# A change to a kernel

A Trainium2 kernel in Tile. Each change is traced through the code before it is run; then its result is given, and at the end why.

## The inputs

From the reference program:

~~~python
D_MODEL = 1024
BATCH = 1
SEQ = 256
DEPTH = 2
CHUNK = 64
Q_BLOCK = 128
NORM_EPS = 1e-6
NEG_INF = -1e30
N_EVEN = (DEPTH + 1) // 2
N_ODD = DEPTH // 2
RWKV_HEAD_DIM = 64
RWKV_WIDTH = D_MODEL // 2
RWKV_HEADS = RWKV_WIDTH // RWKV_HEAD_DIM
DECAY_LORA = 64
ICLR_LORA = 64
GATE_LORA = 160
RWKV_GN_EPS = 1e-5 * RWKV_HEAD_DIM
RWKV_SPLITS = (RWKV_WIDTH, 2 * RWKV_WIDTH, 3 * RWKV_WIDTH,
               3 * RWKV_WIDTH + DECAY_LORA, 3 * RWKV_WIDTH + DECAY_LORA + ICLR_LORA)
RWKV_COLS = 3 * RWKV_WIDTH + DECAY_LORA + ICLR_LORA + GATE_LORA
S5_WIDTH = D_MODEL - RWKV_WIDTH
S5_GROUP = 16
S5_GROUPS = S5_WIDTH // S5_GROUP
S5_STATE = 64
S5_DT_MIN = 1e-3
S5_DT_MAX = 1e-1
IN_COLS = RWKV_COLS + S5_WIDTH
MIX_WIDTH = RWKV_WIDTH + S5_WIDTH
DIFF_HEAD_DIM = 64
DIFF_V_DIM = 2 * DIFF_HEAD_DIM
DIFF_HEADS = D_MODEL // DIFF_V_DIM
DIFF_WIDTH = DIFF_HEADS * DIFF_V_DIM
MEM_LEN = 256
MEM_HEADS = 4
MEM_HEAD_DIM = D_MODEL // MEM_HEADS
D_FF = 2816
N_EXPERTS = 8
TOP_K = 2
def setup_inputs(seed=0):
    out = dict(first_inputs(seed))
    for name, value in second_inputs(seed + 1).items():
        if name != "x":
            out[name + "_2"] = value
    return out
def setup_inputs(seed=0):
    import zlib
    import numpy as np
    out = dict(_drawn_inputs(seed))
    spreads = {}
    factors = {'norm_xattn': 4.273,
     'norm_mem': 4.042,
     'xa_q_gain': 4.222,
     'xa_k_gain': 3.902,
     'rw_k_k': 8.0,
     's5_lam_re': 64.0,
     's5_b_glu': 2.932,
     'da_lam_q1': 4.105,
     'norm1_g_2': 5.443,
     'q_norm_g_2': 48.912,
     'k_norm_g_2': 44.296,
     'sg_norm_g_2': 64.0,
     'norm2_g_2': 21.605,
     'moe_b_router': 4.763,
     'sg_b_2': 8.0}
    for name, (base, spread) in spreads.items():
        noise = np.random.default_rng([zlib.crc32(name.encode()), seed]).standard_normal(out[name].shape)
        drawn = base * np.exp(spread * noise) if base else spread * noise
        out[name] = jnp.asarray(drawn.astype(out[name].dtype))
    for name, factor in factors.items():
        out[name] = (out[name] * factor).astype(out[name].dtype)
    return out
~~~

## The kernel

This version passes the check below. Parts that the changes do not touch are left out, as marked.

~~~python
import math
from contextlib import ExitStack
import numpy as np
import concourse.bass as bass
import concourse.tile as tile
from concourse import mybir
from concourse.masks import make_identity
F32 = mybir.dt.float32
F32R = mybir.dt.float32r
I32 = mybir.dt.int32
U32 = mybir.dt.uint32
AF = mybir.ActivationFunctionType
ALU = mybir.AluOpType
AX = mybir.AxisListType.X
PSUM = bass.MemoryType.PSUM
EPS = 1e-6
NEG = -1e30
PHASES = ["mix0", "xa0", "ff0", "mix1", "xa1", "ff1", "b0", "bf0", "b1", "bf1"]
JB = 2
LX = 2
LD = 3
LB = 3
LM = 3
SD = 2
RQ = 9
RQ2 = 4
SC = 0
GC = 3
RB = 2
XI, XP = 8, ('A', None)
KV_ORD = ((0, 1, 2, 3), (0, 2, 1, 3))
R0 = 2
R1 = 2
NE = 6
NP = 2
NR = 1
NM = 1
ZN = 2
# ... lines 39 to 44 stand in the diff
def s_tiles(blocks):
    a = np.stack(blocks).reshape(len(blocks) // 2, 2, 8, 128, 128)
    return np.ascontiguousarray(a.transpose(0, 3, 1, 2, 4)).reshape(-1, 128, 2048)
def m_tiles(w):
    n = w.shape[1] // 512
    k = w.shape[0] // 512
    a = w.reshape(k, 4, 128, n, 512).transpose(3, 0, 2, 1, 4)
    return np.ascontiguousarray(a).reshape(n * k, 128, 2048)
def d_tiles(w):
    a = w.reshape(-1, 2, 128, 1024).transpose(0, 2, 1, 3)
    return np.ascontiguousarray(a).reshape(-1, 128, 2048)
def col_blocks(w):
    return [w[:, i:i + 128] for i in range(0, w.shape[1], 128)]
def tok(a):
    return np.ascontiguousarray(a.reshape(2, 128, -1).transpose(1, 0, 2))
def layout(I, phases):
    A = {}
    cols, off = [], {}
    def col(name, v):
        v = np.asarray(v, np.float32).reshape(-1, 128).T
        off[name] = (sum(c.shape[1] for c in cols), v.shape[1])
        cols.append(v)
    def dup(v):
        return np.concatenate([v, v])
    A["x"] = tok(I["x"][0])
    A["mem"] = tok(I["mem"][0])
    for l in range(2):
        for n in ("norm_mix", "norm_xattn", "norm_mem", "norm_ffn"):
            col(n + str(l), I[n][l])
        for n in ("xa_q_gain", "xa_k_gain"):
            col(n + str(l), I[n][l])
    for l in range(2):
        A["w_kv%d" % l] = m_tiles(I["xa_w_kv"][l])
        A["w_q%d" % l] = m_tiles(I["xa_w_q"][l])
        A["w_o%d" % l] = d_tiles(I["xa_w_o"][l])
    g, u = col_blocks(I["ff_w_gate"][0]), col_blocks(I["ff_w_up"][0])
    A["w_ffu"] = s_tiles([b for p in zip(g, u) for b in p])
    A["w_ffd"] = d_tiles(I["ff_w_down"][0])
# ... lines 83 to 140 left out
    cs = np.concatenate([np.cos(ar), np.cos(ar), np.cos(ac), np.cos(ac)], 1)
    sn = np.concatenate([-np.sin(ar), np.sin(ar), -np.sin(ac), np.sin(ac)], 1)
    A["rope"] = np.concatenate([tok(cs), tok(sn)], 2).astype(np.float32)
    def swap(v):
        return v.reshape(2, 2, 16)[:, ::-1].reshape(64)
    for l in range(2):
        col("norm1_" + str(l), I["norm1_g_2"][l])
        col("norm2_" + str(l), I["norm2_g_2"][l])
        col("sg_b" + str(l), I["sg_b_2"][l])
        for i in range(3):
            col("conv%d_%d" % (l, i), I["conv_w_2"][l, i])
            col("fconv%d_%d" % (l, i), I["ffn_conv_w_2"][l, i])
        qg, kg = I["q_norm_g_2"][l], I["k_norm_g_2"][l]
        A["rows%d" % l] = np.ascontiguousarray(np.broadcast_to(
            np.concatenate([qg, swap(qg), kg, swap(kg), I["sg_norm_g_2"][l]]), (128, 512)))
        A["sgw%d" % l] = np.ascontiguousarray(I["sg_w_2"][l].transpose(2, 0, 1)).reshape(128, 512)
        A["w_in%d" % l] = m_tiles(I["w_in_2"][l])
        A["w_out%d" % l] = d_tiles(I["w_out_2"][l])
        up = col_blocks(I["ffn_w_up_2"][l])
        A["w_bfu%d" % l] = s_tiles([b for p in zip(up[:22], up[22:]) for b in p])
        A["w_bfd%d" % l] = d_tiles(I["ffn_w_down_2"][l])
    mt = []
    for e in range(8):
        g, u = m_tiles(I["moe_w_gate"][0, e]), m_tiles(I["moe_w_up"][0, e])
        d = d_tiles(I["moe_w_down"][0, e])
        mt.append(np.concatenate([np.stack([a.reshape(7, 2, 128, 2048) for a in (g, u, d)], 1).reshape(42, 128, 2048)]))
    A["w_moe"] = np.concatenate(mt)
    A["w_router"] = np.ascontiguousarray(I["moe_w_router"][0].reshape(8, 128, 8).transpose(1, 0, 2)).reshape(128, 64)
    A["b_router"] = np.ascontiguousarray(np.broadcast_to(I["moe_b_router"][0], (128, 8)))
    A["tri"] = np.triu(np.ones((128, 128), np.float32), 1)
    A["cols"] = np.ascontiguousarray(np.concatenate(cols, 1))
    return A, off
class Rows(list):
    pass
def build(tc, dram, off, out, phases):
    nc = tc.nc
    ctx = ExitStack()
# ... lines 178 to 184 stand in the diff
    V, S, G, T = nc.vector, nc.scalar, nc.gpsimd, nc.tensor
    def psA(shape=(128, 512), tag=None):
        nonlocal ps_i
        ps_i += 1
        return pp.tile(list(shape), F32, tag=tag or "AD"[ps_i % 2], name="psA", bufs=2)
    def psB(shape=(128, 512)):
        return pp.tile(list(shape), F32, tag="B", name="psB", bufs=2)
    def psC(shape=(128, 512)):
        return pp.tile(list(shape), F32, tag="C", name="psC", bufs=2)
    h = cp.tile([128, 2, 1024], F32, name="h")
    ht = [h[:, t] for t in range(2)]
    for n in range(2):
        for t in range(2):
            nc.sync.dma_start(h[:, t, n * 512:n * 512 + 512], dram("x")[:, t, n * 512:n * 512 + 512])
    cols = cp.tile([128, dram("cols").shape[1]], F32, name="cols")
    S.dma_start(cols, dram("cols"))
    def col(name, i=0):
        o, n = off[name]
        return cols[:, o + i:o + i + 1]
    def colr(name):
        o, n = off[name]
        return cols[:, o:o + n]
    ident = cp.tile([128, 128], F32, name="ident")
    make_identity(nc, ident)
# ... lines 209 to 214 stand in the diff
        src = src if len(src.shape) == 2 else src.rearrange("a p c -> (a p) c")
        h2 = []
        for j in range(2):
            s = slice(j * 1024, j * 1024 + 1024)
            r = s
            if j == 0 or rawc == 1024:
                raw_i += 1
                m = raw_i % (nraw + RQ + RQ2)
                q, b = (wp, nraw) if not rq or m >= RQ + RQ2 else (rq[0], RQ) if m < RQ else (rq[1], RQ2)
                raw = q.tile([128, rawc], F32, tag="raw", name="raw", bufs=b)
                nc.sync.dma_start(raw, src if rawc == 2048 else src[:, s])
            if rawc == 1024:
# ... lines 227 to 234 stand in the diff
            return hi[:, o % 1024:o % 1024 + n], lo[:, o % 1024:o % 1024 + n]
        return cut
    def drive(*gens, bg=iter(()), slow=iter(()), every=1):
        nonlocal rounds
        gens = list(gens)
        while gens:
            for g in list(gens):
                try:
                    next(g)
                except StopIteration:
                    gens.remove(g)
            rounds += 1
            if rounds % every == 0:
                next(slow, None)
            if pace is None:
                next(bg, None)
            else:
                with tc.issue_after(pace.ins):
                    next(bg, None)
    def every(g, n):
        while True:
            for _ in range(n):
                next(g, None)
            yield
    def every_n(g, n):
        i = 0
        for _ in g:
            i += 1
            if i % n == 0:
                yield
    def idle(n):
        for _ in range(n):
            yield
    def chain(*fns):
        for f in fns:
            yield from f
    def mm3(ps, ah, al, bh, bl, st, sp):
        T.matmul(ps, ah, bh, start=st, stop=False)
        T.matmul(ps, ah, bl, start=False, stop=False)
        T.matmul(ps, al, bh, start=False, stop=sp)
    def rsqrt(x, n, eng=None, pool=None):
# ... lines 276 to 280 left out
        V.tensor_scalar(t.bitcast(I32), x.bitcast(I32), 1, None, op0=ALU.logical_shift_right)
        V.tensor_scalar(y.bitcast(I32), t.bitcast(I32), -1.0, 1597463007.0, op0=ALU.mult, op1=ALU.add)
        V.tensor_scalar(xm, x, -0.5, None, op0=ALU.mult)
        for _ in range(3):
            eng.tensor_tensor(t, xm, y, op=ALU.mult)
            eng.tensor_tensor(t, t, y, op=ALU.mult)
            eng.scalar_tensor_tensor(y, t, 1.5, y, op0=ALU.add, op1=ALU.mult)
        return y
    def rms_of(ss, n, count, eps):
        x = ap.tile([128, n], F32, tag="rs_in%d" % n, name="rs_in", bufs=2)
        V.tensor_scalar(x, ss, 1.0 / count, eps, op0=ALU.mult, op1=ALU.add)
        return rsqrt(x, n)
    def rms_fold(ss, n, count, eps, rm):
        x = ap.tile([128, 2, n], F32, tag="rs_in%d" % (2 * n), name="rs_in", bufs=2)
        r2 = ap.tile([128, 2], F32, tag="r2", name="r2", bufs=2)
        V.scalar_tensor_tensor(r2, rm.y, 1.0 / count, rm.y, op0=ALU.mult, op1=ALU.mult)
        V.tensor_tensor(x, ss, r2[:, :, None].to_broadcast([128, 2, n]), op=ALU.mult)
        x2 = x.rearrange("p t n -> p (t n)")
        V.tensor_scalar(x2, x2, eps, None, op0=ALU.add)
        y = rsqrt(x2, 2 * n)
        z = ap.tile([128, 2, n], F32, tag="rf%d" % n, name="rf", bufs=2)
        V.tensor_tensor(z, y.rearrange("p (t n) -> p t n", t=2), rm.y[:, :, None].to_broadcast([128, 2, n]), op=ALU.mult)
        return z
    def split(hi, lo, src, scale=None):
        if scale is None:
            i = S.copy(hi, src)
            V.tensor_sub(lo, src, hi.bitcast(F32))
        else:
            i = S.activation(hi, src, AF.Copy, scale=scale)
            V.scalar_tensor_tensor(lo, src, scale, hi.bitcast(F32), op0=ALU.mult, op1=ALU.subtract)
        return i
    def norm_new(gain, tag="C", xp=None):
        p = xp or np_
        if gain == "norm_ffn1":
            wr = ap.tile([128, 8, 8], F32, name="wr")
            S.dma_start(wr, dram("w_router").rearrange("p (k e) -> p k e", k=8))
            G.tensor_tensor(wr, wr, colr(gain)[:, :, None].to_broadcast([128, 8, 8]), op=ALU.mult)
            return (p.tile([128, 2, 1024], F32R, tag="xTh", name="hnh", bufs=1),
                    p.tile([128, 2, 1024], F32R, tag="xTl", name="hnl", bufs=1),
                    np_.tile([128, 4, 2], F32, tag="ss", name="ss", bufs=2), gain, tag,
                    wr, [psB() for _ in range(2)])
        return (p.tile([128, 8, 256], F32R, tag="xTh", name="xTh", bufs=1),
# ... lines 323 to 328 stand in the diff
        for a in range(4):
            k = 4 * n + a
            tr = T.transpose(ps[:, a], x[t][:, k * 128:(k + 1) * 128], ident)
# ... lines 332 to 338 stand in the diff
        else:
            for a in range(4):
                k = 4 * n + a
                sp = split(hi[:, k, ts], lo[:, k, ts], ps[:, a], col(gain, k))
        jp, w = junk_at or (ap, 512)
        for i in range(512 // w):
            j = jp.tile([128, w], F32, tag="junk", name="junk", bufs=JB if jp is ap else 1)
            c = n * 512 + i * w
            S.activation(j, x[t][:, c:c + w], AF.Square, accum_out=ss[:, c // w, t:t + 1])
        if gain == "norm_ffn1":
            c = slice(n * 512, n * 512 + 512)
            split(hi[:, t, c], lo[:, t, c], x[t][:, c])
        return tr
    def norm_end(nm):
        hi, lo, ss, gain, tag = nm[:5]
        n = 1024 // (junk_at or (ap, 512))[1]
        while n > 1:
            n //= 2
            V.tensor_tensor(ss[:, :n], ss[:, :n], ss[:, n:2 * n], op=ALU.add)
        x = np_.tile([128, 2], F32, tag="rs_in", name="rs_in", bufs=2)
        V.tensor_scalar(x, ss[:, 0], 1.0 / 1024, EPS, op0=ALU.mult, op1=ALU.add)
        y = rsqrt(x, 2, pool=np_)
        rm = Rows(y[:, t:t + 1] for t in range(2))
        rm.y = y
        return (hi, lo, rm) + ((nm[6],) if gain == "norm_ffn1" else ())
    def norm_T(x, gain, tag="C", xp=None):
        nonlocal ready
        if x is ht and ready is not None:
            r, ready = ready, None
            return r
        nm = norm_new(gain, tag, xp)
        for n in range(2):
            for t in range(2):
                norm_part(nm, x, n, t)
        return norm_end(nm)
    def bcast_row(r, pool, o=None):
        if o is None:
            o = pool.tile([128, 256], F32, name="rrow")
        ps = psC((128, 2, 128))
# ... lines 378 to 381 left out
        S.copy(o, ps.rearrange("p a b -> p (a b)"))
        return o
    def proj_M(xh, xl, name, c, tag=None):
        ps = [psA(tag=tag) for _ in range(2)]
        for j in range(2):
            w = wt(name, 2 * c + j)
# ... lines 388 to 400 left out
    def down_acc(y, xh, xl, name, i, first, last):
        w = wt(name, i)
        for kk in range(2):
            k = 2 * i + kk
            for n in range(2):
                for t in range(2):
                    ts = slice(t * 128, t * 128 + 128)
                    mm3(y[t][n], xh(k)[:, ts], xl(k)[:, ts], *w(kk * 1024 + n * 512, 512),
                        k == 2 * first, k == 2 * last + 1)
    def down_last(y, xh, xl, name, tiles):
        nonlocal ready
        w = [wt(name, j) for j in tiles]
        nm = norm_new(nxt) if nxt else None
        tr = []
        for g, (n, t) in enumerate(((0, 0), (0, 1), (1, 0), (1, 1))):
            s = slice(n * 512, n * 512 + 512)
            ts = slice(t * 128, t * 128 + 128)
            with tc.issue_after(tr[g - 2].ins) if nm and g >= 2 else ExitStack():
# ... lines 419 to 429 left out
    def out_proj(xh, xl, name, last=2, order=(0, 1, 2, 3)):
        y = [[psA(tag=g) for _ in range(2)] for g in "AD"]
# ... lines 432 to 435 left out
    def mem_kv(l, tag, st, xp=None):
        m = [wp.tile([128, 1024], F32, tag="raw", name="mem", bufs=nraw) for _ in range(2)] if rawc == 1024 else None
        if m is None:
            m2 = wp.tile([128, 2, 1024], F32, tag="raw", name="mem", bufs=nraw)
# ... lines 440 to 462 left out
        for c in KV_ORD[l]:
            ps = [psA(tag=tag) for _ in range(2)]
            for j in range(2):
                w = wt("w_kv%d" % l, 2 * c + j)
# ... lines 467 to 480 left out
            kn = [st.tile([128, 512], F32, tag="kn", name="kn", bufs=2) for _ in range(2)]
            for t in range(2):
                S.copy(kn[t], ps[t])
# ... lines 484 to 486 left out
    def open_kv(l):
        mem_ctx[l] = ExitStack()
        mem_pools[l] = mem_ctx[l].enter_context(
            tc.tile_pool(name="kv%d" % l, bufs=1, side="right", reuse_waits="tile"))
    def head_norm(src, rm, nh, d, st=None):
        ss = ap.tile([128, 2, nh], F32, tag="hn%d" % nh, name="hn", bufs=2)
        for t in range(2):
# ... lines 494 to 497 left out
            if nh <= 2:
                for a in range(nh):
                    jj = j if st is not None else j[:, a * d:(a + 1) * d]
                    x = src[t][:, a * d:(a + 1) * d]
                    S.activation(jj, x, AF.Square, accum_out=ss[:, t, a:a + 1])
# ... lines 503 to 507 left out
    def xattn(l):
# ... lines 509 to 512 left out
        def attn(c):
            ps = yield from proj_M(xh, xl, "w_q%d" % l, c)
            q = ap.tile([128, 2, 512], F32, tag="q", name="q", bufs=2)
            for t in range(2):
                S.copy(q[:, t], ps[t])
            rq = head_norm([q[:, t] for t in range(2)], rm, 2, 256)
            qT = ap.tile([128, 4, 256], F32, tag="qT", name="qT", bufs=2)
            for b2 in range(2):
# ... lines 521 to 525 left out
                S.copy(qT[:, 2 * b2:2 * b2 + 2].rearrange("p a t -> p (a t)"), pt.rearrange("p a t c -> p (a t c)"))
# ... lines 527 to 554 left out
            for b2 in range(2):
                po = psA((128, 2, 256), XP[c]) if XP[c] else psB((128, 2, 256))
# ... lines 557 to 567 left out
    def diff_attn():
# ... lines 569 to 577 left out
        ones = ap.tile([128, 128], F32, name="ones")
        G.memset(ones, 1.0)
# ... lines 580 to 583 left out
        T.matmul(pl[:, :2], ones, lp, start=True, stop=True)
# ... lines 585 to 587 left out
        V.tensor_tensor(nlam, le[:, 1:2], le[:, 0:1], op=ALU.subtract)
# ... lines 589 to 595 left out
        def qk(c, scale):
            ps = yield from proj_M(xh, xl, "w_qkv", c, tags[0])
            qn = ap.tile([128, 2, 512], F32, tag="qn", name="qn", bufs=2)
            for t in range(2):
                S.copy(qn[:, t], ps[t])
# ... lines 601 to 606 left out
            for b2 in range(2):
# ... lines 608 to 614 left out
                if scale is None:
                    S.copy(o, i)
# ... lines 617 to 627 left out
        def attn(c):
            qT, kT, v = qkvs[c]
            po = [psA((128, 4, 128), "A") for _ in range(2)]
            for i2 in range(2):
                pts = [psC((128, 3, 128)) for _ in range(2)]
                for t in range(2):
                    n = 128 * (t + 1)
                    sc = [psB((128, 2, 256)) for _ in range(2)]
# ... lines 636 to 663 left out
                for x in range(2):
                    i = 2 * i2 + x
                    at = ap.tile([128, 3, 128], F32, tag="at", name="at", bufs=2)
                    S.copy(at, pts[x])
# ... lines 668 to 674 left out
            for t in range(2):
                on = ap.tile([128, 4, 128], F32, tag="qn", name="on", bufs=2)
                S.copy(on, po[t])
# ... lines 678 to 692 left out
        def paced(g):
            nonlocal pace
# ... lines 695 to 698 left out
        for _ in qkv(0):
            pass
        tags[0] = "D"
        pace = None
        open_kv(1)
        kv = mem_kv(1, "D", ap, ap)
# ... lines 705 to 716 left out
        S.activation(o, ps, AF.Copy, scale=w[1])
# ... lines 718 to 720 left out
    def block2(l):
# ... lines 722 to 752 left out
        for t in range(2):
            S.copy(qr[:, t], psq[t])
# ... lines 755 to 759 left out
        for b2 in range(2):
# ... lines 761 to 765 left out
            S.copy(qT[:, 2 * b2:2 * b2 + 2].rearrange("p a t -> p (a t)"), pt.rearrange("p a t c -> p (a t c)"))
# ... lines 767 to 770 left out
        for t in range(2):
            S.copy(kr[:, t], psk[t][:, :128])
# ... lines 773 to 781 left out
        def attn():
# ... lines 783 to 786 left out
            S.copy(kT.rearrange("p g t -> p (g t)"), pt.rearrange("p g t c -> p (g t c)"))
            yield
            def soft(g, t):
                sc = [psB((128, 2, 256)) if t == 0 else psA((128, 2, 256), "D") for _ in range(2)]
# ... lines 791 to 811 left out
            pTs = [ap.tile([128, 4, 2, 256], F32, tag="bpT", name="bpT", bufs=2) for _ in range(2)]
# ... lines 813 to 831 left out
            for u in [(g, t) for g in range(2) for t in range(2)] + [None, None]:
# ... lines 833 to 835 left out
                if len(pend) > 1 or not u and pend:
                    e = pend.pop(0)
# ... lines 838 to 841 left out
        def rest():
# ... lines 843 to 846 left out
            for t in range(2):
                S.copy(vr[:, t], pss[t][:, :256])
# ... lines 849 to 887 left out
    def mix0():
        nonlocal junk_at
        with tc.tile_pool(name="z", bufs=1, reuse_waits="tile") as zp:
# ... lines 891 to 893 left out
            def zpair(i):
                w = wt("w_z", i)
                for b in range(2):
# ... lines 897 to 899 left out
                    ps = psA((128, 256), "A")
# ... lines 901 to 905 left out
            with tc.tile_pool(name="rw", bufs=1, reuse_waits="tile") as rp:
                open_kv(0)
                zx, s5x = ExitStack(), ExitStack()
                zxp = zx.enter_context(tc.tile_pool(name="zx", bufs=1, side="right", reuse_waits="tile"))
                junk_at = (zxp, 512)
                xh, xl, rm = norm_T(ht, "norm_mix0", xp=zxp)
                bcast_row(rm, zp, rrow)
                with tc.tile_pool(name="s5prep", bufs=1, reuse_waits="tile") as sp:
                    s5c = s5_prep(zp, sp)
                def s5():
                    zx.close()
                    sp = s5x.enter_context(tc.tile_pool(name="s5", bufs=1, side="right", reuse_waits="tile"))
# ... lines 918 to 921 left out
            with tc.tile_pool(name="mo", bufs=1, reuse_waits="tile") as sp:
                junk_at = (sp, 512)
# ... lines 924 to 929 left out
                junk_at = None
    def rwkv(rp, zpair, ya, uT, rrow, s5g):
# ... lines 932 to 985 left out
        nonlocal junk_at
        junk_at = (rp, 256)
        kv = mem_kv(0, "D", rp)
        mctx = ExitStack()
# ... lines 990 to 997 left out
        def blocks_of(order, *fns):
            nonlocal pace
# ... lines 1000 to 1004 left out
        def turn(out, x):
            nonlocal pace
# ... lines 1007 to 1014 left out
        def ew(p):
# ... lines 1016 to 1036 left out
            D = t3("D", (128, 4, 65), 4)
            G.memset(D[:, :, 0:1], 1.0)
            S.activation(D[:, :, 1:], ch(th), AF.Exp, scale=cdec)
# ... lines 1040 to 1050 left out
            KR = t3("KR", (128, 2, 4, 64), NP)
            V.tensor_tensor(KR[:, 0], ch(kq), D[:, :, :64], op=ALU.mult)
            V.tensor_tensor(KR[:, 1], ch(r), D[:, :, 1:], op=ALU.mult)
# ... lines 1054 to 1066 left out
            st[p] = (D, KR, b, kt, v)
            yield
        def mat(p):
            D, KR, b, kt, v = st[p]
            W = t2("W", (128, 2, 2, 2, 128))
            p1 = [psB((128, 2, 2, 128)) for _ in range(2)]
# ... lines 1073 to 1084 left out
            S.copy(TZ[:, 0], pt)
# ... lines 1086 to 1088 left out
            def fill0():
# ... lines 1090 to 1093 left out
                S.copy(VB, px)
                return VB
            def fill1():
# ... lines 1097 to 1101 left out
                S.copy(KT, py[:, 0])
                S.copy(X[:, :, 0], py[:, 1])
                return KT, X
            def fill2():
                pz = psB((128, 4, 64))
                blocks_of(QQ, lambda c, i, f, g, hh, q, c2: T.matmul(pz[g, i], W[g, hh, 1, c2, :64], VB[g, 0, i], start=True, stop=True))
                S.copy(X[:, :, 1], pz)
            for j in range(5):
# ... lines 1110 to 1121 left out
                lo = 1 if j == 4 else 0
                if not lo:
# ... lines 1124 to 1128 left out
                S.copy(TN[:, lo:], pT[:, lo:])
# ... lines 1130 to 1140 left out
            pm = [psC((128, 3, 2, 64)) for _ in range(2)]
# ... lines 1142 to 1146 left out
            for q in range(2):
                S.copy(MT[:, q::2], pm[q][:, 0])
                V.tensor_tensor(ST[:, q + 1:4:2], pm[q][:, 2, :2 - q], D[:, q:3:2, 64:65].to_broadcast([128, 2 - q, 64]), op=ALU.mult)
                V.tensor_tensor(HT[:, q::2], pm[q][:, 1], KR[:, 1, q::2], op=ALU.add)
            yield
            for c in range(1, 3):
# ... lines 1153 to 1155 left out
                V.scalar_tensor_tensor(ST[:, c + 1], pS, D[:, c, 64:65], ST[:, c + 1], op0=ALU.mult, op1=ALU.add)
                yield
            po = [psB((128, 2, 2, 64)) for _ in range(2)]
# ... lines 1159 to 1166 left out
            S.copy(ot, po[0].rearrange("p h c v -> p c h v"))
# ... lines 1168 to 1173 left out
            V.tensor_tensor(ct, ot, ms[:, :4, None].to_broadcast([128, 4, 64]), op=ALU.subtract)
# ... lines 1175 to 1197 left out
        def zrest():
            for _ in zg:
# ... lines 1200 to 1211 left out
    def s5_prep(zp, sp):
# ... lines 1213 to 1240 left out
        V.scalar_tensor_tensor(dt, q, 1.0, s, op0=ALU.add, op1=ALU.mult)
# ... lines 1242 to 1246 left out
        V.scalar_tensor_tensor(rho, q, 1.0, s, op0=ALU.add, op1=ALU.mult)
# ... lines 1248 to 1275 left out
        br, bi, w1, w2 = t16("br"), t16("bi"), t16("w1"), t16("w2")
        tt(hs, hs, hs, ALU.mult)
        tt(br, rm1, co, ALU.mult)
        V.scalar_tensor_tensor(br, hs, -2.0, br, op0=ALU.mult, op1=ALU.add)
        tt(bi, rho, si, ALU.mult)
        wr, wi = t16("wr"), t16("wi")
        tt(w1, br, lr, ALU.mult)
# ... lines 1283 to 1285 left out
        tt(w2, br, li, ALU.mult)
        tt(wi, w1, w2, ALU.subtract)
# ... lines 1288 to 1296 left out
        for i, (x, y, op) in enumerate(((wr, wi, ALU.subtract), (wi, wr, ALU.add))):
# ... lines 1298 to 1301 left out
        for j2 in range(2):
# ... lines 1303 to 1307 left out
            S.copy(WB[:, 2 * j2:2 * j2 + 2], pt)
        pw = [(co, si)]
        for i in range(7):
# ... lines 1311 to 1314 left out
            tt(qc, m1, m2, ALU.subtract)
# ... lines 1316 to 1319 left out
    def s5_table(sp, q):
# ... lines 1321 to 1325 left out
        for i in range(7):
# ... lines 1327 to 1329 left out
            for o, x, y, op in ((ct, pc, ps, ALU.subtract), (sT, ps, pc, ALU.add)):
# ... lines 1331 to 1335 left out
    def s5_main(sp, q, yab, uT):
        ct, sT, rho, WB, cc = q["ct"], q["sT"], q["rho"], q["WB"], q["cc"]
        pc, ps = q["pw"][7]
        yT = yab[:, 4:]
        for j in range(4):
            py = psA((128, 256), "A")
            for x2 in range(2):
                gs = slice(4 * j + 2 * x2, 4 * j + 2 * x2 + 2)
                R = sp.tile([128, 2, 2, 2, 128], F32, tag="R", name="R", bufs=NR)
                for x in range(2):
                    y = 2 * x2 + x
                    gp = 4 * j + y
                    pb = psA((128, 2, 2, 128), "A")
# ... lines 1349 to 1358 left out
                    G.tensor_tensor(R[:, x, 1], M[:, 1], N[:, 0], op=ALU.subtract)
# ... lines 1360 to 1362 left out
                for c in range(2):
# ... lines 1364 to 1369 left out
                    if c == 0:
# ... lines 1371 to 1373 left out
                        V.tensor_tensor(iv[:, :, 0], i2[:, :, 0], i3[:, :, 1], op=ALU.subtract)
                        V.tensor_tensor(iv[:, :, 1], i2[:, :, 1], i3[:, :, 0], op=ALU.add)
                for x in range(2):
                    y = 2 * x2 + x
                    gp = 4 * j + y
                    cb = ct[:, gp, None, None, :].to_broadcast([128, 2, 2, 128])
                    sb = sT[:, gp, None, None, :].to_broadcast([128, 2, 2, 128])
                    M = sp.tile([128, 2, 2, 128], F32, tag="M", name="M", bufs=NM)
                    N = sp.tile([128, 2, 2, 128], F32, tag="N", name="N", bufs=NM)
                    V.tensor_tensor(M, R[:, x], cb, op=ALU.mult)
                    G.tensor_tensor(N, R[:, x], sb, op=ALU.mult)
                    V.tensor_tensor(R[:, x, 0], M[:, 0], N[:, 1], op=ALU.subtract)
                    G.tensor_tensor(R[:, x, 1], M[:, 1], N[:, 0], op=ALU.add)
                    for i in range(2):
                        T.matmul(py[32 * y:32 * y + 32], cc[:, i, gp], R[:, x, i].rearrange("p c t -> p (c t)"),
                                 start=i == 0, stop=i == 1, tile_position=(0, 32 * y))
                yield
            y = sp.tile([128, 256], F32, tag="y", name="y", bufs=1)
            V.scalar_tensor_tensor(y, uT[:, j], col("s5_d", j), py, op0=ALU.mult, op1=ALU.add)
            y2 = sp.tile([128, 256], F32, tag="N", name="y2", bufs=NM)
            S.activation(y2, y, AF.Square)
            V.tensor_scalar(y2, y2, 0.044715, 1.0, op0=ALU.mult, op1=ALU.add)
            V.tensor_tensor(y2, y2, y, op=ALU.mult)
            S.activation(y2, y2, AF.Tanh, scale=math.sqrt(2.0 / math.pi))
            V.tensor_scalar(y, y, 0.5, None, op0=ALU.mult)
            V.scalar_tensor_tensor(yT[:, j], y2, 1.0, y, op0=ALU.add, op1=ALU.mult)
            yield
    def s5_glu(sp, q, yab):
        yT = yab[:, 4:]
        yh = sp.tile([128, 4, 256], F32R, name="yh")
        yl = sp.tile([128, 4, 256], F32R, name="yl")
        split(yh, yl, yT)
        hb = sp.tile([128, 4], F32, name="hb")
        V.tensor_scalar(hb, colr("s5_b_glu"), 0.5, None, op0=ALU.mult)
        w = wt("w_glu", 0)
        for j in range(4):
            pg = psB((128, 256))
            for k in range(4):
                mm3(pg, *w(k * 512 + j * 128, 128), yh[:, k], yl[:, k], k == 0, k == 3)
            th = sp.tile([128, 256], F32, tag="y", name="gth", bufs=2)
# ... lines 1414 to 1437 stand in the diff
            V.scalar_tensor_tensor(lg[:, t], pl[t][:, :8], rm[t], br, op0=ALU.mult, op1=ALU.add)
            V.max(mx[:, t], lg[:, t])
            V.max_index(mi[:, t], mx[:, t], lg[:, t])
        mf = ap.tile([128, 2, 2], F32, name="mf")
        V.tensor_copy(mf, mi[:, :, :2])
        e = ap.tile([128, 2, 2, 8], F32, name="me")
        V.tensor_tensor(e, iota8[:, None, None, :].to_broadcast([128, 2, 2, 8]),
                        mf[:, :, :, None].to_broadcast([128, 2, 2, 8]), op=ALU.is_equal)
        V.tensor_tensor(mk, e[:, :, 0], e[:, :, 1], op=ALU.add)
        pp_ = psC((128, 3, 8))
        T.matmul(pp_[:, 0], tri, mk[:, 0], start=True, stop=True)
        T.matmul(pp_[:, 1], tri, mk[:, 1], start=True, stop=False)
        T.matmul(pp_[:, 1], ones, mk[:, 0], start=False, stop=True)
# ... lines 1451 to 1457 stand in the diff
        V.tensor_copy(ci, cm)
        def gates():
            w = ap.tile([128, 3, 2], F32, name="mw")
            V.tensor_tensor(w[:, 0], mx[:, :, 1], mx[:, :, 0], op=ALU.subtract)
            S.activation(w[:, 2], w[:, 0], AF.Exp)
            V.tensor_scalar(w[:, 0], w[:, 2], 1.0, None, op0=ALU.add)
            V.reciprocal(w[:, 1], w[:, 0])
            V.tensor_tensor(w[:, 2], w[:, 2], w[:, 1], op=ALU.mult)
            V.tensor_tensor(e, e, w[:, 1:].rearrange("p i t -> p t i")[:, :, :, None].to_broadcast([128, 2, 2, 8]),
                            op=ALU.mult)
            V.tensor_tensor(gt, e[:, :, 0], e[:, :, 1], op=ALU.add)
        def gather(cs, first=False):
            n = len(cs)
            oh = ap.tile([128, 2, 2, 128], F32R, tag="oh", name="oh", bufs=1)
            for t in range(2):
                for i, c in enumerate(cs):
                    V.tensor_scalar(oh[:, t, i], iota, c[t], None, op0=ALU.is_equal)
            xh = ap.tile([128, 8, 2, 128], F32R, tag="xeh", name="xeh", bufs=2)
            xl = ap.tile([128, 8, 2, 128], F32R, tag="xel", name="xel", bufs=2)
            for k2 in range(4):
                pt = psB((128, 2, 2, 128)) if first and k2 >= 2 else psC((128, 2, 2, 128))
                for a in range(2):
                    k = 2 * k2 + a
                    for t in range(2):
                        for i, s in enumerate((hnh, hnl)):
                            T.matmul(pt[:, a, :n].rearrange("p n s -> p (n s)"), s[:, t, k * 128:(k + 1) * 128],
                                     oh[:, t, :n].rearrange("p n s -> p (n s)"),
                                     start=t == 0 and i == 0, stop=t == 1 and i == 1)
                for a in range(2):
                    k = 2 * k2 + a
                    split(xh[:, k, :n], xl[:, k, :n], pt[:, a, :n], col("norm_ffn1", k))
            ot = ap.tile([128, 2, 2, 128], F32R, tag="ohT", name="ohT", bufs=2)
            pt = psC((128, 2, 2, 128))
            pr = psC((128, 2))
            for i in range(n):
                for t in range(2):
                    T.transpose(pt[:, i, t], oh[:, t, i].bitcast(F32), ident)
                for t in range(2):
                    T.matmul(pr[:, i:i + 1], oh[:, t, i].bitcast(F32), rm[t], start=t == 0, stop=t == 1)
            S.copy(ot[:, :n], pt[:, :n])
            rs = ap.tile([128, 2, 2], F32, tag="rsl", name="rsl", bufs=2)
            V.tensor_scalar(rs[:, 0, :n], pr[:, :n], 0.5, None, op0=ALU.mult)
# ... lines 1500 to 1505 stand in the diff
                    w = wt("w_moe", base + (c * 6 + 4 + jj))
                    for kk in range(2):
                        k = 2 * jj + kk
                        for n in range(2):
                            mm3(y[n], hh[:, k], hl[:, k], *w(kk * 1024 + n * 512, 512), c == 0 and k == 0, c == 6 and k == 3)
            pend, nx = None, None
            for c in range(7):
                pg, pu = [psA(tag=a) for a in "AD"] if first and c == 0 else [psB(), psB()]
# ... lines 1514 to 1519 stand in the diff
                if pend is not None:
                    down(*pend)
                if c == SC and scatter is not None:
                    scatter()
                if c == GC and mid is not None:
                    nx = mid()
                th = ap.tile([128, 512], F32, tag="mth", name="mth", bufs=2)
                S.activation(th, pg, AF.Tanh, scale=rs[:, 0, x:x + 1])
                V.scalar_tensor_tensor(th, th, 1.0, pg, op0=ALU.add, op1=ALU.mult)
                V.scalar_tensor_tensor(th, th, rs[:, 1, x:x + 1], pu, op0=ALU.mult, op1=ALU.mult)
                pt = psC((128, 4, 128))
                for k in range(4):
                    T.transpose(pt[:, k], th[:, k * 128:(k + 1) * 128], ident)
                hh = ap.tile([128, 4, 128], F32R, tag="mhh", name="mhh", bufs=2)
                hl = ap.tile([128, 4, 128], F32R, tag="mhl", name="mhl", bufs=2)
                split(hh, hl, pt)
                pend = (c, hh, hl)
            def scat():
                down(*pend)
                for n in range(2):
                    yh = ap.tile([128, 512], F32R, tag="yh", name="yh", bufs=1)
                    yl = ap.tile([128, 512], F32R, tag="yl", name="yl", bufs=1)
                    split(yh, yl, y[n])
                    for t in range(2):
                        ps = psC()
                        T.matmul(ps, ot[:, x, t], yh, start=True, stop=False)
                        T.matmul(ps, ot[:, x, t], yl, start=False, stop=True)
                        s = slice(n * 512, n * 512 + 512)
                        V.scalar_tensor_tensor(h[:, t, s], ps, g[t], h[:, t, s], op0=ALU.mult, op1=ALU.add)
            return scat, nx
        def pair(e2):
            return gather([[pos[:, t, e:e + 1] for t in range(2)] for e in (2 * e2, 2 * e2 + 1)], e2 == 0)
        scat, cur = None, pair(0)
        gates()
        for e in range(8):
            mid = (lambda: pair(e // 2 + 1)) if e % 2 and e < 7 else None
# ... lines 1556 to 1561 stand in the diff
                pc = ap.tile([128, 2, 1], F32, name="opc")
                gc = ap.tile([128, 2, 1], F32, name="ogc")
                V.tensor_scalar(pc, pos[:, :, bass.ds(ev, 1)], -128.0, None, op0=ALU.add)
                V.tensor_copy(gc, gt[:, :, bass.ds(ev, 1)])
                expert(ev * 42, *gather([[pc[:, t] for t in range(2)]]), 0, [gc[:, t] for t in range(2)])[0]()
    def ffn(l):
        xh, xl, rm = norm_T(ht, "norm_ffn0" if l is None else "norm2_%d" % l)
        rrow = bcast_row(rm, ap)
        hts = {}
        wu, wd = ("w_ffu", "w_ffd") if l is None else ("w_bfu%d" % l, "w_bfd%d" % l)
        def t256(name, bufs=2):
            return ap.tile([128, 256], F32, tag=name, name=name, bufs=bufs)
        w2 = [wt(wu, j) for j in range(2)]
        first = [[psA((128, 256), g) for g in "AD"], [psB((128, 256)) for _ in range(2)]]
        for kh in range(2):
            for j in range(2):
                for b in range(2):
                    for k in range(4 * kh, 4 * kh + 4):
                        mm3(first[j][b], *w2[j]((b * 8 + k) * 128, 128), xh[:, k], xl[:, k], k == 0, k == 7)
        y = [[psA(tag=g) for _ in range(2)] for g in "AD"]
        for j in range(22):
            if j < 2:
                ps = first[j]
            else:
                w = wt(wu, j)
                pj = psB((128, 2, 256))
                ps = [pj[:, b] for b in range(2)]
                for b in range(2):
                    for k in range(8):
                        mm3(ps[b], *w((b * 8 + k) * 128, 128), xh[:, k], xl[:, k], k == 0, k == 7)
            if j >= 3 and j % 2 == 1 and j < 21:
                down_acc(y, lambda k: hts[k][0], lambda k: hts[k][1], wd, j // 2 - 1, 0, -1)
            g, u, th = t256("fg"), t256("fu"), t256("th")
            V.tensor_tensor(g, ps[0], rrow, op=ALU.mult)
            if l is None:
                V.scalar_tensor_tensor(u, ps[1], 0.5, rrow, op0=ALU.mult, op1=ALU.mult)
            else:
                V.tensor_tensor(u, ps[1], rrow, op=ALU.mult)
                g, u = conv3(g, l, "fconv", j), conv3(u, l, "fconv", 22 + j)
            S.activation(th, g, AF.Tanh, scale=0.5)
            V.scalar_tensor_tensor(th, th, 1.0, g, op0=ALU.add, op1=ALU.mult)
            V.scalar_tensor_tensor(th, th, 1.0 if l is None else 0.5, u, op0=ALU.mult, op1=ALU.mult)
            hh = ap.tile([128, 256], F32R, tag="hh", name="hh", bufs=6)
            hl = ap.tile([128, 256], F32R, tag="hl", name="hl", bufs=6)
            split(hh, hl, th)
            hts[j] = (hh, hl)
        down_last(y, lambda k: hts[k][0], lambda k: hts[k][1], wd, (9, 10))
    gains = {"xa0": "norm_xattn0", "ff0": "norm_ffn0", "mix1": "norm_mix1", "xa1": "norm_xattn1", "ff1": "norm_ffn1",
             "b0": "norm1_0", "bf0": "norm2_0", "b1": "norm1_1", "bf1": "norm2_1"}
    rqx = None
    for pi, ph in enumerate(phases):
        nxt = gains[phases[pi + 1]] if pi + 1 < len(phases) else None
        if BUFS.get(ph, WBUF) != (nraw, nw, rawc):
            if wp is not None:
                wctx.close()
            wctx = ExitStack()
            nraw, nw, rawc = BUFS.get(ph, WBUF)
            wp = wctx.enter_context(tc.tile_pool(name="wp", bufs=1, reuse_waits="tile"))
# ... lines 1620 to 1625 stand in the diff
        with tc.tile_pool(name=ph, bufs=1, reuse_waits="tile") as ap:
            if ph == "mix0":
                mix0()
            elif ph in ("xa0", "xa1"):
                l = int(ph[2])
                if l not in mem_state:
                    open_kv(l)
                    drive(mem_kv(l, "D", ap, ap))
                xattn(l)
                mem_ctx[l].close()
            elif ph == "mix1":
                diff_attn()
            elif ph == "ff0":
                ffn(None)
            elif ph == "ff1":
                moe()
                rq = None
            elif ph in ("b0", "b1"):
                block2(int(ph[1]))
            elif ph in ("bf0", "bf1"):
                ffn(int(ph[2]))
        if ph == "ff1" or ph == "xa1" and "ff1" not in phases:
            rqx.close()
    wctx.close()
    for l in mem_ctx:
        mem_ctx[l].close()
    if phases[-1] == "ff1":
        nc.sync.dma_start(out.rearrange("(t p) d -> p t d", p=128), h)
    ctx.close()
def make(inputs, phases=PHASES):
    import concourse.bacc as bacc
    I = {k: np.asarray(v) for k, v in inputs.items()}
    A, off = layout(I, phases)
    nc = bacc.Bacc("TRN2", target_bir_lowering=False, num_devices=1)
    aps = {}
    def dram(name):
        if name not in aps:
# ... lines 1663 to 1674 left out
~~~

## The check

Each version is built for the chip and then run in the instruction-level simulator with its race detector on. The run must end, and the outputs must be finite and agree with the reference within bounds. A version can fail by a data race, a semaphore race, a deadlock, NaN or inf, wrong values, a read of memory that it has not written, or a refusal by the build. The simulator fills memory that was never written with NaN and refuses most reads of bytes that still belong to an earlier tile. Tile gives a tile its slot at its first write; tiles of one tag take their slots in the order in which the code first writes them, while other ready work may be reordered; a deadlock over slots is found when the kernel is built. The race detector takes semaphore waits and drains, with what follows from them, as order. Queue order serves between TensorE's matmuls and transposes, except in the row-tile case below; on another engine it does not order a compute instruction's write after an earlier compute instruction's read, whatever the distance. It also counts as data races, when nothing orders them, two engines on one PSUM bank and 32-partition quadrant, reads included; two matmuls from different row tiles of one tiling mode into one bank and quadrant; and two Pool instructions in which different Q7 cores both read or both write the same 16 partitions, the cores being counted from each operand's start partition. A wait on an engine's compute instruction covers its earlier compute instructions. Most reads of SBUF or PSUM bytes last written under another tensor's name are refused, padding included.

## Change 1, to the kernel above

~~~diff
--- before.py
+++ after.py
@@ -39,6 +39,7 @@
 EI = 2
 SE = 2
 SG = 1
+WARM = 18
 WBUF = (6, 6, 1024)
 BUFS = {"mix0": (3, 2, 1024)}
 ZB = ["WA", "G0", "k0", "r0", "v0", "k1", "r1", "v1", "u0", "u1", "u2", "u3", "k2", "r2", "v2", "k3", "r3", "v3", "G1", "Z"]
@@ -178,7 +179,7 @@
     cp = ctx.enter_context(tc.tile_pool(name="cp", bufs=1))
     wp = None
     nraw, nw, rawc = 0, 0, 0
-    junk_at = None
+    junk_at, hold, ahead, consts, copied = None, None, {}, None, None
     pp = ctx.enter_context(tc.tile_pool(name="pp", bufs=1, space=PSUM))
     ap = None
     ps_i, pace, rounds, ready, nxt, rq, raw_i = 0, None, 0, None, None, None, -1
@@ -209,6 +210,8 @@
     np_ = ctx.enter_context(tc.tile_pool(name="np", bufs=1, side="right", reuse_waits="tile"))
     def wt(name, i):
         nonlocal raw_i
+        if isinstance(i, int) and (name, i) in ahead:
+            return ahead.pop((name, i))
         if not isinstance(i, int):
             i = bass.ds(i, 1)
         src = dram(name)[i]
@@ -227,8 +230,10 @@
                 r = slice(0, 1024)
             hi = wp.tile([128, 1024], F32R, tag="whi", name="whi", bufs=nw)
             lo = wp.tile([128, 1024], F32R, tag="wlo", name="wlo", bufs=nw)
-            S.copy(hi, raw[:, r])
-            V.tensor_tensor(lo, raw[:, r], hi.bitcast(F32), op=ALU.subtract)
+            with tc.issue_after(hold[0].ins) if hold else ExitStack():
+                S.copy(hi, raw[:, r])
+            with tc.issue_after(hold[1].ins) if hold else ExitStack():
+                V.tensor_tensor(lo, raw[:, r], hi.bitcast(F32), op=ALU.subtract)
             h2.append((hi, lo))
         def cut(o, n):
             hi, lo = h2[o // 1024]
@@ -323,6 +328,7 @@
                 p.tile([128, 8, 256], F32R, tag="xTl", name="xTl", bufs=1),
                 np_.tile([128, 4, 2], F32, tag="ss", name="ss", bufs=2), gain, tag)
     def norm_part(nm, x, n, t):
+        nonlocal copied
         hi, lo, ss, gain, tag = nm[:5]
         ts = slice(t * 128, t * 128 + 128)
         ps = psA((128, 4, 128), tag)
@@ -332,7 +338,7 @@
         if gain == "norm_ffn1":
             wr, lg = nm[5:]
             xT = ap.tile([128, 4, 128], F32, tag="xTr", name="xTr", bufs=2)
-            S.copy(xT, ps)
+            copied = S.copy(xT, ps)
             for a in range(4):
                 k = 4 * n + a
                 T.matmul(lg[t][:, :8], xT[:, a], wr[:, k], start=k == 0, stop=k == 7)
@@ -1414,24 +1420,31 @@
             S.activation(th, pg, AF.Tanh, scale=0.5, bias=hb[:, j:j + 1])
             V.tensor_scalar(th, th, 0.5, 0.5, op0=ALU.mult, op1=ALU.add)
             V.tensor_tensor(yab[:, 4 + j], th, yT[:, j], op=ALU.mult)
-    def moe():
-        br = ap.tile([128, 8], F32, name="br")
+    def moe_consts(p):
+        br = p.tile([128, 8], F32, name="br")
         S.dma_start(br, dram("b_router"))
-        tri0 = ap.tile([128, 128], F32, tag="mth", name="tri0", bufs=2)
+        tri0 = p.tile([128, 128], F32, name="tri0")
         S.dma_start(tri0, dram("tri"))
-        tri = ap.tile([128, 128], F32R, name="tri")
+        tri = p.tile([128, 128], F32R, name="tri")
         G.tensor_scalar(tri, tri0, 1.0, None, op0=ALU.mult)
         G.memset(tri0, 1.0)
-        ones = ap.tile([128, 128], F32R, name="ones")
+        ones = p.tile([128, 128], F32R, name="ones")
         G.tensor_scalar(ones, tri0, 1.0, None, op0=ALU.mult)
-        iota = ap.tile([128, 128], F32, name="iota")
+        iota = p.tile([128, 128], F32, name="iota")
         G.iota(iota, pattern=[[1, 128]], base=-1000, channel_multiplier=0, allow_small_or_imprecise_dtypes=True)
-        iota8 = ap.tile([128, 8], F32, name="iota8")
+        iota8 = p.tile([128, 8], F32, name="iota8")
         G.iota(iota8, pattern=[[1, 8]], base=0, channel_multiplier=0, allow_small_or_imprecise_dtypes=True)
+        return br, tri, ones, iota, iota8
+    def moe():
+        nonlocal hold
+        br, tri, ones, iota, iota8 = consts
         lg = ap.tile([128, 2, 8], F32, name="lg")
         mk = ap.tile([128, 2, 8], F32R, name="mk")
         gt = ap.tile([128, 2, 8], F32, name="gt")
         hnh, hnl, rm, pl = norm_T(ht, "norm_ffn1")
+        warm = psA(tag="D")
+        for _ in range(WARM):
+            T.matmul(warm, hnh[:, 0, :128], hnh[:, 0, :512], start=True, stop=True)
         mx = ap.tile([128, 2, 8], F32, name="mx")
         mi = ap.tile([128, 2, 8], U32, name="mi")
         for t in range(2):
@@ -1451,7 +1464,7 @@
         T.matmul(pp_[:, 2], ones, mk[:, 0], start=True, stop=False)
         T.matmul(pp_[:, 2], ones, mk[:, 1], start=False, stop=True)
         pos = ap.tile([128, 2, 8], F32, name="pos")
-        V.scalar_tensor_tensor(pos, mk.bitcast(F32), -1000.0, pp_[:, :2], op0=ALU.mult, op1=ALU.add)
+        hold = copied, V.scalar_tensor_tensor(pos, mk.bitcast(F32), -1000.0, pp_[:, :2], op0=ALU.mult, op1=ALU.add)
         cm = ap.tile([128, 1], F32, name="cm")
         V.tensor_reduce(cm, pp_[:, 2], axis=AX, op=ALU.max)
         ci = ap.tile([128, 1], I32, name="ci")
@@ -1500,6 +1513,7 @@
             V.tensor_tensor(rs[:, 1, :n], rs[:, 0, :n], pr[:, :n], op=ALU.mult)
             return xh, xl, ot, rs
         def expert(base, xh, xl, ot, rs, x, g, scatter=None, mid=None, first=False):
+            nonlocal hold
             y = [psA(tag=a) for a in "AD"]
             def down(c, hh, hl):
                 for jj in range(2):
@@ -1514,6 +1528,7 @@
                 for m, ps in ((0, pg), (1, pu)):
                     for jj in range(2):
                         w = wt("w_moe", base + (c * 6 + m * 2 + jj))
+                        hold = hold if first and c == 0 and (m, jj) < (1, 0) else None
                         for kk in range(4):
                             k = 4 * jj + kk
                             mm3(ps, xh[:, k, x], xl[:, k, x], *w(kk * 512, 512), k == 0, k == 7)
@@ -1556,6 +1571,8 @@
             scat, nx = expert(e * 42, *cur, e % 2, [gt[:, t, e:e + 1] for t in range(2)], scat, mid, e == 0)
             cur = nx or cur
         scat()
+        for j in range(2):
+            ahead["w_in0", j] = wt("w_in0", j)
         cnt = nc.values_load(ci[0:1, 0:1], min_val=0, max_val=256)
         with tc.If(cnt > 128):
             with tc.For_i(0, 8, 1) as ev:
@@ -1620,6 +1637,7 @@
         if ph in ("xa1", "ff1") and rqx is None:
             rqx = ExitStack()
             rqn = rqx.enter_context(tc.tile_pool(name="rq", bufs=1, reuse_waits="tile"))
+            consts = moe_consts(rqn)
         if ph == "ff1":
             rq, raw_i = (rqn, rqx.enter_context(
                 tc.tile_pool(name="rq2", bufs=1, side="right", reuse_waits="tile"))), -1
~~~

### Trace

1. Hunks in order.
 - `WARM = 18` is a new constant.
 - `junk_at, hold, ahead, consts, copied` gives five targets five values.
 - `wt` returns an entry of `ahead` if one exists.
 - In `wt` the `whi` copy and the `wlo` subtract are traced under `tc.issue_after` when `hold` is set.
 - `norm_part` keeps the ScalarE copy of `xT` in `copied`.
 - `moe_consts(p)` takes the constants out of `moe`. `tri0` loses the tag `mth` and gets its own slot.
 - `moe` adds `warm`, a PSUM tile of tag "D", with 18 matmuls.
 - `hold` is set at the write of `pos` and cleared in `expert`.
 - Two tiles of `w_in0` are loaded before the `If`.
 - `consts` is built in pool `rq` at the start of xa1.

2. Python scoping. `hold` is bound in `build`; `moe` declares `nonlocal hold`, and the nested `expert` does too, so both resolve to `build`. `wt` only reads `hold`, and `ahead` is mutated in place. `copied` is nonlocal in `norm_part` and only read in `moe`. `consts` is assigned in `build`'s own loop. All names resolve.

3. Is `copied` None when `hold` is used? In phase xa1, `nxt` is "norm_ffn1", so `down_last` makes `nm = norm_new(nxt)`. If the parts were not traced there, `norm_T` inside `moe` would trace them. Either way the `gain == "norm_ffn1"` branch runs before `pos`, so `hold[0].ins` is a real ScalarE instruction, and `hold[1].ins` a VectorE one.

4. Life of `hold`. After `pos`, `pair(0)` and `gates()` call no `wt`. In expert 0 with c = 0, `wt` runs for (m, jj) = (0,0), where (0,0) < (1,0) keeps it; for (0,1), kept; for (1,0), where the test is false after that load and `hold` becomes None. So three loads, six halves, carry the edges. Every later trip, the dynamic loop included, sees None, so no edge crosses into the `If`.

5. Can the edges close a cycle? The copies wait for `copied`, traced earlier, and the subtracts wait for `pos`, also earlier. `pos` needs `mk`, `tri`, `ones` and the router logits. None of those needs a weight of expert 0, a `wlo` slot or a `raw` slot taken by these loads. The edges point backward in code order, the same way as first writes within a tag. No cycle.

6. `warm`. It is `psA(tag="D")`, 128x512 fp32, exactly one 2 KiB bank. Operands are `hnh[:, 0, :128]` and `hnh[:, 0, :512]`, both F32R. Written before? `split(hi[:, t, c], ...)` with t = 0 and n = 0 covers columns 0 to 511, so every byte read is written under the name `hnh`. Contraction is 128 partitions and N is 512, both legal.

7. Bank use. Tags A, D, B and C with 2 buffers each fill 8 banks, unchanged. The D slots held xa1's accumulators, whose readers feed `h` and thus `hnh`. -style order aside, expert 0 then takes D for `pu` and D for `y[1]`; freeing `warm` needs only its 18 matmuls, which TensorE runs in order into one tile. Nothing reads `warm`, so its contents cannot reach an output. `pl` is in tag B and is not touched.

8. Does the extra `ps_i` matter? It flips the parity for later untagged `psA`. A `proj_M` without a tag takes a pair, so it gets one A and one D under either parity. The bodies in `block2` are left out; the printed pairs stay balanced.

9. Constants. `tri0` gets a DMA, is read by `G.tensor_scalar(tri, tri0, ...)`, then `G.memset(tri0, 1.0)`, then is read for `ones`. Tile orders these through the tile's history. Every operand is in SBUF, legal for GpSimd. `iota`, used by the loop's `gather`, lives in `rqn`, closed only after phase ff1. `consts` is set when `rqx is None`, once, before `moe`.

10. Space in ff1, bytes per partition:
 - `h` 8192, `ident` 512
 - wp 18 x 4096 = 73728
 - `xTh`, `xTl` 16384
 - rq and rq2 13 x 4096 = 53248
 - ap: `oh` 2048, `xeh` and `xel` 32768, `ohT` 4096, `mth` 4096, `mhh` and `mhl` 8192, `yh` and `yl` 4096, together 55296

 The sum is 207360. Moved constants are 32 + 512 + 512 + 512 + 32 = 1600, the new `tri0` slot 512, and small tiles near 1100, giving about 210570 plus `cols`. Against about 212,800, about 2,200 bytes remain for `cols`, some 550 columns. The printed columns are 72 for block-1 norms and gains, 32 for norm1 and norm2, 8 for `sg_b`, six `conv` of 2 = 12, and six `fconv` of 44 = 264; the remainder is left out. Growth is only 512 bytes here and about 2.1 KiB in xa1, where the total cannot be formed. The margin is thin but no overflow is shown.

11. `ahead`. Two loads of `w_in0` take 4 `whi` and 4 `wlo` of 6 slots each and hold them until b0. Does the loop body starve? Between the load and b0, the `If` and `For_i` call `expert`, where each `wt` needs 2 `whi` and 2 `wlo`, used by `mm3` straight after. The remaining 2 of each serve one load at a time: the next `wt` waits for matmuls already traced. `down` also takes one load at a time. Slots come from a free pool, so the held tiles need not be released in turn. Hence no cycle, only less overlap.

12. Does the pool survive? ff1 and b0 both use `WBUF`, so `wp` is not closed between them. The `raw` slots for these loads may be in `rq`, closed after ff1, but only the copy and the subtract read them; the `cut` closure reads `whi` and `wlo` only.

13. Right data in b0? The key is ("w_in0", j) with j = 0, 1, which is `proj_M` with c = 0, popped once. The weights do not depend on activations, so early loading is value-neutral. If b0 starts with another c, two free slots still suffice for one load at a time. Its order is left out. Both loads are traced outside the `If`, so they run whether or not it is taken.

14. Weighing. The riskiest access is the use of `ahead` tiles across the dynamic loop with two slots left; each `wt` being consumed at once by `mm3` closes it. The next risk is the 512-byte growth against a thin SBUF margin. No race, unwritten read or wrong value was found. The forecast is a pass.

Verdict before the run: it passes the check (chance of passing: 80 in 100).

### Result

The version deadlocked.

~~~text
DeadlockException: Deadlock detected!
Tile whi_18997 (needed by I-18906, BassTileConditionalBlock from kernel.py::1577) is waiting for a slot of tag 'whi' (without tag= or offset=, a tile's tag is its name) of pool 'wp' (bufs=6); only 4 of that tag's slots are held (by whi_18870, whi_18876, whi_18882, whi_18888), but this control-flow block can't start until as many are free as its body uses.
If the tiles on a line above must be live at the same time, raise bufs= for their tag or give some of them another tag.
  line 1690, in kernel: nc, arrays = make(inputs)
  line 1685, in make: with tile.TileContext(nc, schedule_with_timeline_sim=True) as tc:
~~~

## Trying a fix

The message names the block of line 1577, `with tc.If(cnt > 128):`. It can start only with as many `whi` slots free as its body uses. Four of the six are held, by whi_18870, whi_18876, whi_18882 and whi_18888. These are the two halves each of the change's two `wt("w_in0", j)`, traced just before the `If` and last read in b0, which follows the block. The `expert` in the body makes 7 x 6 = 42 `wt` calls, 84 `whi` tiles, so it cycles through all six slots, while two are free. Step 11 counted slots call by call, but the block reserves them at entry. `wlo` has the same slip. The repair tried here lets nothing hold these slots across the block. Own slots for eight tiles would need 32768 bytes per partition, so the loads move behind the block.

~~~diff
--- before.py
+++ after.py
@@ -1572,6 +1572,4 @@
             cur = nx or cur
         scat()
-        for j in range(2):
-            ahead["w_in0", j] = wt("w_in0", j)
         cnt = nc.values_load(ci[0:1, 0:1], min_val=0, max_val=256)
         with tc.If(cnt > 128):
@@ -1582,4 +1580,6 @@
                 V.tensor_copy(gc, gt[:, :, bass.ds(ev, 1)])
                 expert(ev * 42, *gather([[pc[:, t] for t in range(2)]]), 0, [gc[:, t] for t in range(2)])[0]()
+        for j in range(2):
+            ahead["w_in0", j] = wt("w_in0", j)
     def ffn(l):
         xh, xl, rm = norm_T(ht, "norm_ffn0" if l is None else "norm2_%d" % l)
~~~

At the `If` every earlier `whi` and `wlo` tile has its last reader before the block, as in the passing kernel, so all six slots can be freed. Behind it the two loads take four of six and still precede b0's norm. No tile is added. The remaining risk is the left-out order of loads in `block2`: it has two free slots per tag until the w_in0 pair is used, and a wait there could deadlock. A fault in the moved constants could also have been hidden. Chance of passing: 86 in 100.

The patched version passed the check.

The pass confirms that the two loads fit once they are traced behind the block, and that the `hold` edges, `warm` and the moved constants stand with them; no hunk was tested alone, and the patched version was not run on a chip. The patch cures the fault. It gives up preloading `w_in0` ahead of the conditional. Dropping the preload is another place to mend. What the try says of loads inside `block2` was a guess at left-out lines.

## Why change 1 failed

The deciding rule is in the message: a control-flow block starts only when as many slots of a tag are free as its whole body uses. Here the holders are read by b0's matmuls, which work on a norm of `h`, and the block writes `h`. They cannot be freed before the block has run, so block and holders wait on each other. That b0 reads them in this way rests on the name `w_in0` and on `gains`; the lines of `block2` that do it are left out.

Before the change, every weight tile loaded ahead of the `If` had its last matmul ahead of it too, so all slots of `whi` and `wlo` could be free at its start.

On a chip. The build stops while the instructions are being ordered, so no program exists and nothing reaches a chip.

The trace in hindsight. Step 11 reached the place and the right count (four of six held) but closed it with "The remaining 2 of each serve one load at a time". It assumed that slots inside the block are granted load by load, as in straight code. A Tile `If` is scheduled as one unit, with which outside instructions cannot interleave, so its slots have to be free when it starts. The printed lines showed the rest: `WBUF` gives six, and the preloaded tiles are kept for b0.

Step 14 named this as the riskiest access and closed it with the same argument. Step 13's "two free slots still suffice" concerns b0's own loads, behind the block, and is not this fault. The thin margin of step 10 was not the fault either: the patched version keeps those allocations and passes.

To carry over. When tiles are preloaded before a Tile `If` or loop and still read after it, subtract the slots they hold from `bufs` and compare the rest with the slots that the body uses of that tag as a whole, not load by load. Here the body's 84 `whi` tiles share six slots, and the kernel passes when all six can be free.
